# A change to a kernel

A Trainium2 kernel in Tile. Each change is traced through the code before it is run; then its result is given, and at the end why.

## The inputs

From the reference program:

~~~python
D_MODEL = 2048
BATCH = 1
SEQ = 256
DEPTH = 2
N_A_LAYERS = DEPTH // 2
N_B_LAYERS = DEPTH - N_A_LAYERS
NORM_EPS = 1e-6
RWKV_HEAD_SIZE = 64
RWKV_HEADS = D_MODEL // RWKV_HEAD_SIZE
DECAY_LORA = 96
AAA_LORA = 96
MV_LORA = 64
GN_EPS = 64e-5
NSA_HEADS = 16
NSA_GROUPS = 4
NSA_REP = NSA_HEADS // NSA_GROUPS
NSA_HEAD_DIM = D_MODEL // NSA_HEADS
NSA_WIDTH = NSA_HEADS * NSA_HEAD_DIM
KV_WIDTH = NSA_GROUPS * NSA_HEAD_DIM
N_BRANCH = 3
CMP_BLOCK = 32
CMP_STRIDE = 16
CMP_HIDDEN = 256
SEL_BLOCK = 64
SEL_TOP_N = 16
WINDOW = 512
Q_BLOCK = 64
ROPE_DIM = NSA_HEAD_DIM // 4
ROPE_THETA = 500000.0
NEG_INF = -1e30
FORCE_BONUS = 1e4
kernel_name = 'hybrid_rwkv7_nsa_yoco'
_drawn_inputs = setup_inputs
def setup_inputs(seed: int = 0) -> dict:
    key = jax.random.key(seed)
    ks = jax.random.split(key, 32)
    D = D_MODEL
    na, nb = N_A_LAYERS, N_B_LAYERS
    nv = max(na - 1, 0)
    nrm = lambda i, shape, s: jax.random.normal(ks[i], shape, jnp.float32) * s
    return {
        'x': nrm(0, (BATCH, SEQ, D), 1.0),
        'a_norm_g': 1.0 + nrm(1, (na, D), 0.02),
        'a_mu': jax.random.uniform(ks[2], (na, 6, D), jnp.float32),
        'a_w_rkvz': nrm(3, (na, 4, D, D), D ** -0.5),
        'a_w0': jax.random.uniform(ks[4], (na, D), jnp.float32, minval=-6.0, maxval=0.0),
        'a_w1': nrm(5, (na, D, DECAY_LORA), D ** -0.5),
        'a_w2': nrm(6, (na, DECAY_LORA, D), 0.1 * DECAY_LORA ** -0.5),
        'a_a0': nrm(7, (na, D), 0.1),
        'a_a1': nrm(8, (na, D, AAA_LORA), D ** -0.5),
        'a_a2': nrm(9, (na, AAA_LORA, D), 0.1 * AAA_LORA ** -0.5),
        'a_v0': nrm(10, (nv, D), 0.1),
        'a_v1': nrm(11, (nv, D, MV_LORA), D ** -0.5),
        'a_v2': nrm(12, (nv, MV_LORA, D), 0.1 * MV_LORA ** -0.5),
        'a_k_k': 0.85 + nrm(13, (na, D), 0.02),
        'a_k_a': 1.0 + nrm(14, (na, D), 0.02),
        'a_r_k': nrm(15, (na, RWKV_HEADS, RWKV_HEAD_SIZE), 0.1),
        'a_ln_g': 1.0 + nrm(16, (na, D), 0.02),
        'a_ln_b': nrm(17, (na, D), 0.02),
        'a_w_o': nrm(18, (na, D, D), D ** -0.5),
        'kv_norm_g': 1.0 + nrm(19, (D,), 0.02),
        'kv_w': nrm(20, (D, 6 * KV_WIDTH), D ** -0.5),
        'cmp_pe': nrm(21, (2, CMP_BLOCK, NSA_HEAD_DIM), 0.1),
        'cmp_w1': nrm(22, (2, CMP_BLOCK * NSA_HEAD_DIM, CMP_HIDDEN), (CMP_BLOCK * NSA_HEAD_DIM) ** -0.5),
        'cmp_w2': nrm(23, (2, CMP_HIDDEN, NSA_HEAD_DIM), CMP_HIDDEN ** -0.5),
        'b_norm_g': 1.0 + nrm(24, (nb, D), 0.02),
        'b_w_in': nrm(25, (nb, D, 2 * NSA_WIDTH + N_BRANCH * NSA_HEADS), D ** -0.5),
        'b_gate_b': nrm(26, (nb, N_BRANCH * NSA_HEADS), 0.1),
        'b_w_o': nrm(27, (nb, NSA_WIDTH, D), NSA_WIDTH ** -0.5),
        'final_g': 1.0 + nrm(28, (D,), 0.02),
    }
def setup_inputs(seed=0):
    import zlib
    import numpy as np
    out = dict(_drawn_inputs(seed))
    spreads = {}
    factors = {'a_norm_g': 2.949,
     'a_w1': 8.0,
     'a_w2': 8.0,
     'a_a0': 2.905,
     'a_a1': 3.117,
     'a_a2': 3.094,
     'a_k_k': 8.0,
     'a_k_a': 5.961,
     'a_ln_g': 6.762,
     'a_ln_b': 6.572,
     'kv_norm_g': 8.0,
     'cmp_pe': 3.892,
     'b_norm_g': 8.0,
     'b_gate_b': 8.0,
     'final_g': 2.738}
    for name, (base, spread) in spreads.items():
        noise = np.random.default_rng([zlib.crc32(name.encode()), seed]).standard_normal(out[name].shape)
        drawn = base * np.exp(spread * noise) if base else spread * noise
        out[name] = jnp.asarray(drawn.astype(out[name].dtype))
    for name, factor in factors.items():
        out[name] = (out[name] * factor).astype(out[name].dtype)
    return out
~~~

## The kernel

This version passes the check below. Parts that the changes do not touch are left out, as marked.

~~~python
import math
from contextlib import ExitStack
import numpy as np
import concourse.bass as bass
import concourse.tile as tile
from concourse import mybir
from concourse._compat import with_exitstack
F32 = mybir.dt.float32
F32R = mybir.dt.float32r
AF = mybir.ActivationFunctionType
OP = mybir.AluOpType
AX = mybir.AxisListType
PSUM = bass.MemoryType.PSUM
T, D, NK = 256, 2048, 16
LORA = 96
CH = 64
NCH = T // CH
DECAY = math.exp(-0.5)
NEG = -1e30
NCMP = 15
# ... lines 21 to 24 left out
def _layout():
# ... lines 26 to 28 left out
    f["ident"] = np.eye(128)
    f["bo"] = (p[:, None] // 64 == np.arange(2)[None])
    f["mi"] = (p % 64)[:, None] <= q[None]
    f["mst"] = (p % 64)[:, None] < q[None]
    f["rst"] = np.tile((np.arange(T) % CH != 0)[None], (128, 1))
    half_d = 16
    inv = (np.float32(500000.0) ** (-np.arange(half_d, dtype=np.float32) / np.float32(half_d))).astype(np.float32)
    pos = (np.arange(2)[None] * 128 + p[:, None]).astype(np.float32)
    ang = (pos[:, :, None] * inv[None, None]).astype(np.float32)
    f["cos"] = np.cos(ang.astype(np.float64)).reshape(128, 32)
    f["sin"] = np.sin(ang.astype(np.float64)).reshape(128, 32)
    angc = ((16.0 * (p % NCMP) + 31.0).astype(np.float32)[:, None] * inv[None]).astype(np.float32)
    f["ccos"] = np.cos(angc.astype(np.float64))
    f["csin"] = np.sin(angc.astype(np.float64))
    f["caus"] = np.where(p[None] <= p[:, None], 0.0, NEG)
    tt = np.arange(2)[None] * 128 + p[:, None]
    cend = 16 * np.arange(NCMP) + 31
    vis = cend[None, None] <= tt[:, :, None]
    f["vis"] = np.where(vis | ~vis.any(-1, keepdims=True), 0.0, NEG).reshape(128, 2 * NCMP)
    f["anyv"] = vis.any(-1)
    f["vm"] = [[(r // 64 == i) and (r % 64 // 16 in rows) for i in range(2) for rows in ((0, 2), (1,))] for r in range(128)]
    cols, parts, off = {}, [], 0
    for k, v in f.items():
        v = np.asarray(v, np.float32)
        cols[k] = (off, v.shape[1])
        parts.append(v)
        off += v.shape[1]
    return cols, np.ascontiguousarray(np.concatenate(parts, 1))
COLS, BLOB = _layout()
RAWB, AHEAD, SPLB = 5, 3, 2
HS, HSK = 300, 4
W1D, CXG = 5, 1
# ... lines 61 to 67 stand in the diff
PACES, PACE, HOLD = (0.0, 1.8, 0.9, 0.9), [0.0], [False]
FILL = (3, 4, 4, 0, 0, 5, 4, 0, 4, 0, 4, 4)
FILLO, LASTFILL = 4, 36
QZ = (0, 25, 24, 1, 2, 23, 22, 21, 3, 20, 19, 18, 4, 17, 16, 15, 14, 13, 12, 11, 10)
SQG, XPG, W2G = 0, 1, 0
ZB = 8
KS, KD = 3, 3
WARM, PRE, KM, MEN = (11, 5, 4, 4), 4, 4, "vsgp"
QTB, QB, PB, TB, OGB, RPB = 1, 8, 3, 3, 1, 1
OLG, VLG = 1, 0
TAILB = 0
AB = dict(PF=(3,4))
OTG = 0
RPG = 0
THB = 0
APOOL = 3
PRI = dict(chPE=0, chE=100, srPE=0, srE=0, skPE=0, skE=0, stE=0, atPE=1000, atE=0, cpPE=0, w=0, mx=0)
DV, DW, DK, DZ, DT, DL, DRM = 2000.0, 1000.0, 1400.0, 1200.0, 1000.0, 8000.0, 1300.0
class Sched:
    def __init__(self):
        self.t = 0.0
        self.bg = []
    def add(self, gen):
        self.bg.append([gen, self.t, None])
    def pump(self):
        for it in list(self.bg):
            if it[1] > self.t:
                continue
            if it[2] is not None and not it[2]():
                continue
            it[2] = None
# ... lines 99 to 125 left out
class Weights:
# ... lines 127 to 134 left out
    def add(self, ap, per, queue=True):
# ... lines 136 to 161 left out
    def low(self, n=99):
        while self.due and n:
            n -= 1
            lv, src, hv, eng = self.due.pop(0)
            eng.tensor_tensor(lv, src, hv.bitcast(F32), op=OP.subtract)
    def ensure(self, n):
        while self.split < min(n, len(self.order)):
# ... lines 169 to 174 left out
            src = self.raw[p][0][:, u * per:(u + 1) * per, :]
# ... lines 176 to 178 left out
            eng = self.nc.gpsimd if self.split in self.on_pool else self.nc.vector
            self.nc.scalar.activation(hv, src, AF.Copy)
            self.due.append((lv, src, hv, eng))
# ... lines 182 to 189 left out
def hybrid_kernel(ctx: ExitStack, tc: tile.TileContext, a: dict, out: bass.AP):
    nc = tc.nc
    V, S, G, PE = nc.vector, nc.scalar, nc.gpsimd, nc.tensor
    sch = Sched()
# ... lines 194 to 207 left out
    dram = ctx.enter_context(tc.tile_pool(name="dram", bufs=1, space=bass.MemoryType.DRAM))
# ... lines 209 to 216 left out
            pool.tile([128, 512 if kind == "bank" else 1024], F32, name=f"{kind}{n}", bufs=1)
# ... lines 218 to 226 left out
    vd = dram.tile([NK, 128, T], F32, name="vd")
    zd = dram.tile([NK, 128, T], F32, name="zd")
    def store_heads(d, nb, tt, t, eng):
        for i in range(2):
            dst = bass.AP(tensor=d.tensor, offset=d.offset + 4 * nb * 128 * T + (2 * tt + i) * CH,
                          ap=[[T, 64], [64 * T, 8], [1, 64]])
            eng.dma_start(dst, t[64 * i:64 * i + 64, :].rearrange("p (n d) -> p n d", d=64))
# ... lines 234 to 237 left out
    def by_rows(w, k0, nk, c0, cols):
        return w[k0 * 128:(k0 + nk) * 128, c0:c0 + cols].rearrange("(k p) c -> p k c", p=128)
    def rows(w, c0, cols, queue=True):
        return [u for k in range(0, NK, 2) for u in W.add(by_rows(w, k, 2, c0, cols), 1, queue)]
    def cols128(w, c0):
        for q in range(2):
            W.add(by_rows(w, 8 * q, 8, c0, 128), 4)
# ... lines 245 to 262 left out
    OSEQ = (("L", 0, 10), ("L", 10, 12), ("R", 0, 12), (1, 0, 12), ("L", 12, 14), ("R", 12, 14), (1, 12, 14), (2, 0, 14),
            ("L", 14, 16), ("R", 14, 16), (1, 14, 16), (2, 14, 16))
    ow = {nb: rows(a["a_w_o"][0], 512 * nb, 512, False) for nb in range(1, 4)}
    for n, side in enumerate("LR"):
        ow[side] = [u for k in range(0, NK, 4) for u in W.add(by_rows(a["a_w_o"][0], k, 4, 256 * n, 256), 2, False)]
    for nb, k0, k1 in OSEQ + ((3, 0, 16),):
        W.queue(ow[nb][k0 // 2:k1 // 2] if nb in ("L", "R") else ow[nb][k0:k1])
# ... lines 270 to 272 left out
    for j in range(2):
        rows(kvw, 512 * j, 512)
        w1 = [u for q in range(8) for u in W.add(by_rows(a["cmp_w1"][j], 4 * q, 4, 0, HID), 2, False)]
        for k, u in enumerate(rows(kvw, 1024 + 1024 * j, 512, False)):
# ... lines 277 to 279 left out
    for ph in QZ:
        if ph < 10:
            c0 = 128 * QB0[ph]
            rows(win, c0, 128 * QB0[ph - 1] - c0 if ph else 2096 - c0)
# ... lines 284 to 307 left out
    def load_x(tt, c0, c1):
        nc.sync.dma_start(xt[:, tt, c0:c1], a["x"][0, tt * 128:(tt + 1) * 128, c0:c1])
# ... lines 310 to 319 left out
    ident = C("ident")
# ... lines 321 to 340 left out
    def square(tt, c0, c1, i, eng):
        sl = xt[:, tt, c0:c1]
        if eng is S:
            S.activation(sq[:, :c1 - c0], sl, AF.Square, accum_out=ss[:, tt, i:i + 1])
        else:
            V.scalar_tensor_tensor(sqv[:, :c1 - c0], sl, 1.0, sl, op0=OP.mult, op1=OP.mult, accum_out=ss[:, tt, i:i + 1])
    def rstd0(tt):
        V.tensor_reduce(rs[:, tt, 0:1], ss[:, tt, :], axis=AX.X, op=OP.add)
# ... lines 349 to 368 left out
    def split_into(src, nm, k):
        h, l = ring(nm, k)
        S.activation(h, src, AF.Copy)
        V.tensor_tensor(l, src, h.bitcast(F32), op=OP.subtract)
# ... lines 373 to 380 left out
    def turn_x(kp):
        px = accp("tp")
        for tt in range(2):
            for i in range(2):
                PE.transpose(px[:, i * 256 + tt * 128:i * 256 + tt * 128 + 128],
                             xt[:, tt, (2 * kp + i) * 128:(2 * kp + i + 1) * 128], ident)
        return px
    warm = accp("warm")[:, :128]
    pp = accp("pp")
    def keep_warm(n, src=None):
        for _ in range(n):
            PE.matmul(warm, ones, ones if src is None else src, start=True, stop=True)
    def turn_half(px, tt, kp):
        for i in range(2):
            PE.transpose(px[kp][:, i * 256 + tt * 128:i * 256 + tt * 128 + 128],
                         xt[:, tt, (2 * kp + i) * 128:(2 * kp + i + 1) * 128], ident)
    def scale(tt, c0, c1):
        sl = xt[:, tt, c0:c1]
        V.tensor_scalar(sl, sl, rs[:, tt, 1:2], None, op0=OP.mult)
    def scale_s(tt, c0, c1):
        sl = xt[:, tt, c0:c1]
        S.activation(sl, sl, AF.Copy, scale=rs[:, tt, 1:2])
    def norm_x(k, px, eng):
        S.activation(xn[:, k, 1:], px, AF.Copy, scale=G_A[:, k:k + 1])
        eng.tensor_tensor(xx[:, k, :], xn[:, k, 0:T], xn[:, k, 1:], op=OP.subtract)
    startup = ExitStack()
    startup.enter_context(tc.manual_schedule(engines={dict(v=V, s=S, g=G, p=PE)[c].engine for c in MEN}))
    if True:
# ... lines 409 to 413 left out
        PE.transpose(pp[:, 0:128], prow[:, 0, :], ident)
# ... lines 415 to 422 left out
        scale(0, 0, 256)
# ... lines 424 to 432 left out
        def norm_half(tt):
            S.activation(xn[:, 0, 1 + 128 * tt:129 + 128 * tt], turned_x[0][:, 128 * tt:128 * tt + 128], AF.Copy, scale=G_A[:, 0:1])
# ... lines 435 to 448 left out
        scale(1, 0, 256)
# ... lines 450 to 466 left out
    def prep(kp):
        if kp == 2:
            banks(tp=(6,))
        px = turned_x[kp] if kp < 2 else turn_x(kp)
        for i in range(2) if kp else ():
            k = 2 * kp + i
            sl = px[:, i * 256:i * 256 + 256]
# ... lines 474 to 476 left out
    def prep_params():
        nc.sync.dma_start(cst[:, 128:], a["blob"][:, 128:])
        for n, v in enumerate((a["a_w0"][0], a["a_a0"][0], a["a_k_a"][0],
# ... lines 480 to 482 left out
        PE.transpose(pp[:, 0:128], prow[:, 1, :], ident)
# ... lines 484 to 489 left out
    def mixgen_v():
        yield lambda: "turned" in phase_done
        for k in range(2, NK):
# ... lines 493 to 500 left out
            if k == 3:
                for tt in range(2):
                    scale(tt, 1024, 1536)
# ... lines 504 to 558 left out
    def store_v(nb, ps):
        for tt in range(2):
            t = ph0.tile([128, 512], F32, name="vst", bufs=2)
            S.activation(t, ps[tt], AF.Copy)
            store_heads(vd, nb, tt, t, nc.sync)
    def phase_v():
        ps = [two() for _ in range(3)]
        lo = accp("lora")
        for q in range(4):
# ... lines 568 to 580 left out
            for i, nm in enumerate(("w", "a")):
# ... lines 582 to 593 left out
    def phase_z(nb):
        ps = two()
        yield from rows_block(ps, "z", 512)
        for tt in range(2):
            th = kph.tile([128, 512], F32, name="zth", bufs=2)
            S.activation(th, ps[tt], AF.Tanh, scale=0.5)
            S.activation(th, th, AF.Copy, scale=0.5, bias=0.5)
# ... lines 601 to 605 left out
    late = tc.alloc_tile_pool(name="late", bufs=1, side="right")
    kph = tc.alloc_tile_pool(name="kph", bufs=1)
    SPW = 512 + NCH * (CH + 1) + 256 + 256
# ... lines 609 to 619 left out
    c3 = lambda x: x.rearrange("p (c t) -> p c t", c=NCH)
    def stage_k(j):
        PE, V, S, G = Ranked(nc.tensor, "skPE"), Ranked(nc.vector, "skE"), Ranked(nc.scalar, "skE"), Ranked(nc.gpsimd, "skE")
# ... lines 623 to 626 left out
        BK = sp[:, 0:512].rearrange("p (c x t) -> p c x t", c=NCH, x=2)
        pp = sp[:, 512:512 + NCH * (CH + 1)].rearrange("p (c t) -> p c t", c=NCH)
        kr = sp[:, SPW - 512:SPW - 256]
        at = sp[:, SPW - 256:]
# ... lines 631 to 640 left out
        S.activation(sqk, pk, AF.Square, scale=KK[:, j:j + 1])
# ... lines 642 to 649 left out
        S.activation(thw, la[:, :256], AF.Tanh, scale=0.5, bias=W0H[:, j:j + 1])
        S.activation(tha, la[:, 256:], AF.Tanh, scale=0.5, bias=A0H[:, j:j + 1])
        V.tensor_scalar(sst, rn[:, 256:260].rearrange("p (a b) -> p a b", a=2), 1e-24, None, op0=OP.max)
        G.tensor_tensor(rnt, sst, half[:, 0:4].rearrange("p (a b) -> p a b", a=2), op=OP.pow)
        S.activation(thw, thw, AF.Copy, scale=0.5, bias=0.5)
# ... lines 655 to 660 left out
        for tt in range(2):
            PE.transpose(rn[:, tt * 128:(tt + 1) * 128], rnx[:, tt * 128:(tt + 1) * 128], ident)
        sch.t += 215
        G.memset(pp[:, :, 0:1], 1.0)
        S.activation(pp[:, :, 1:], c3(cum), AF.Exp, scale=-DECAY)
        pinv = tmp("pinv")
        S.activation(pinv, cum, AF.Exp, scale=DECAY)
        an, f = tmp("an"), tmp("f")
        S.activation(an, tha, AF.Copy, scale=-0.5, bias=-0.5)
        S.activation(f, tha, AF.Identity, scale=KAH[:, j:j + 1], bias=KAM[:, j:j + 1])
        V.tensor_tensor(f, ksb, f, op=OP.mult)
# ... lines 672 to 675 left out
        V.tensor_tensor(an, nk, an, op=OP.mult)
        S.activation(kr, f, AF.Copy, scale=RK[:, j:j + 1])
# ... lines 678 to 685 left out
        for c in range(NCH):
# ... lines 687 to 694 left out
        for odd in range(2):
            for q in range(2):
# ... lines 697 to 700 left out
                src = blocks[r0:r0 + 32].rearrange("p n (e s) -> p (n e) s", e=2) if q else blocks[r0:r0 + 32, :, 0:32]
                nc.sync.dma_start(dst, src)
# ... lines 703 to 712 left out
    def stage_t(b):
        PE, V, S, G = Ranked(nc.tensor, "stE"), Ranked(nc.vector, "stE"), Ranked(nc.scalar, "stE"), Ranked(nc.gpsimd, "stE")
        yield lambda: (8 * b + 7) in a1done and (b == 0 or "scan" in phase_done)
# ... lines 716 to 719 left out
        X = late.tile([128, 1024], F32, name="invX", bufs=1)
# ... lines 721 to 735 left out
        def view(t, r0, c0, n, step, rows, colsn, tr=False):
            base = t[:, r0, c0:c0 + 1]
            ap = [list(base.ap[0]), [step * 33, n], [32, rows], [1, colsn]]
            return bass.AP(tensor=base.tensor, offset=base.offset, ap=ap)
        for lv in (2, 4):
# ... lines 741 to 743 left out
            x = X[:, :n * lv * lv].rearrange("p (n i j) -> p n i j", n=n, i=lv)
            sh = [128, n, lv, lv]
            for k in range(lv):
                colA = view(A, lv, k, n, 2 * lv, lv, 1).to_broadcast(sh)
                rowT = view(Tm, k, 0, n, 2 * lv, 1, lv).to_broadcast(sh)
# ... lines 749 to 752 left out
            for k in range(lv):
                colT = view(Tm, lv, lv + k, n, 2 * lv, lv, 1).to_broadcast(sh)
# ... lines 755 to 759 left out
            V.tensor_copy(view(Tm, lv, 0, n, 2 * lv, lv, lv), m2)
        def dot(out, aa, bb, ni, nj, kk):
            x = X[:, :ni * nj * kk].rearrange("p (i j k) -> p i j k", i=ni, j=nj)
            m = 2 if b and ni * nj * kk > 512 else 1
            for i0, i1 in [(ni * n // m, ni * (n + 1) // m) for n in range(m)]:
# ... lines 765 to 772 left out
                V.tensor_reduce(out[:, i0:i1], x[:, i0:i1], axis=AX.X, op=OP.add)
# ... lines 774 to 777 left out
        for lv in (8, 16):
# ... lines 779 to 782 left out
            for g, o in enumerate(corner):
                turn(Tt[:, g * lv:g * lv + lv], Tm[:, o:o + lv, o:o + lv].rearrange("p k j -> p j k"))
            for g, o in enumerate(corner):
# ... lines 786 to 802 left out
    R = [slice(0, 64), slice(64, 128)]
    H = lambda x, h: R[h ^ x]
    NU = NK // 2
    Yb, SPL0 = [], []
    inverse = lambda d, u, q: bass.AP(tensor=d.tensor, offset=d.offset + (q * 64 + u // 2 * 8 + u % 2) * 1024,
                                      ap=[[32, 32], [2048, NCH], [1, 32]])
    slot = lambda c: c % 2 * 2 + c // 2
    def load_a(U, which="AT"):
        sch.require(lambda: "T" not in which or U // 4 in tdone)
        for x in range(2):
            for h in range(2):
                j, at = 2 * U + x, 64 * (h ^ x) + 32
                if "A" in which:
                    d = abdd[j // 8][1]
                    src = bass.AP(tensor=d.tensor, offset=d.offset + (j % 8 * 8 + h) * 2048, ap=[[32, 32], [4096, NCH], [1, 32]])
                    G.dma_start(A10[at:at + 32, x, :, 0:32], src)
                if "T" in which:
                    G.dma_start(T00[64 * h:64 * h + 32, x, :, 0:32], inverse(tnd[U // 4], (j % 8) * 2 + h, 0))
    def load_y(U, eng=G, qs=(1, 0)):
        sch.require(lambda: U // 4 in tdone)
        for q in qs:
            for x in range(2):
                for h in range(2):
                    at = 64 * (h ^ x) + 32 * q
                    eng.dma_start(Yb[U % 2][at:at + 32, x, :, 32 * q:32 * q + 32],
                                inverse(yvd[U // 4], ((2 * U + x) % 8) * 2 + h, q))
    def phase_z3():
        nonlocal A10, T00, vt, zt
        ps = two()
        for k in range(NK):
            yield from rows_step(ps, "z", k, W.get(), 512)
            used.add(("z", k))
            if k == ZHOOK:
                sch.require(lambda: len(a1done) == 16)
                kph.release()
                early = tc.alloc_tile_pool(name="early", bufs=1, side="right", reuse_waits="tile")
                early_pool.append(early)
                one = lambda name, shape: early.tile(shape, F32, name=name)
                SPL0.extend(one(f"spl0{x}", [128, SPW + 256]) for x in range(2))
                A10 = one("a10", [128, 2, NCH, 64])
                Yb.append(one("Yb0", [128, 2, NCH, 64]))
                T00, vt, zt = [one(n, [128, 2, NCH, 64]) for n in ("t00", "vt", "zt")]
                for t in (Yb[0], A10, T00):
                    G.memset(t, 0.0)
        for tt in range(2):
            th = (vt, zt)[tt].rearrange("p x c d -> p (x c d)")
            S.activation(th, ps[tt], AF.Tanh, scale=0.5)
            S.activation(th, th, AF.Copy, scale=0.5, bias=0.5)
            V.tensor_tensor(th, ps[tt], th, op=OP.mult)
            z3.append(th)
    for j in range(16):
        sch.add(stage_k(j))
    for b in range(2):
        sch.add(stage_t(b))
    for nm, i in ZK:
        sch.run((phase_z3() if i == 3 else phase_z(i)) if nm == "z" else phase_k(i))
    phase_done.update(("z", "k"))
    sch.require(lambda: "mixed" in phase_done and len(a1done) == 16)
    ph1.release()
    scan = tc.alloc_tile_pool(name="scan", bufs=1, reuse_waits="tile")
    psum.release()
    psum = open_psum((("bank", 0), ("bank", 1), ("pair", 2), ("pair", 0), ("pair", 1)))
    banks(acc=(0, 1))
    rps = [accp() for _ in range(2)]
# ... lines 867 to 873 stand in the diff
    BKT = [[one(f"bkt{i}{x}", [128, NCH - 1, 2, 64]) for x in range(2)] for i in range(2)]
    mb = one("mb", [128, 2, T])
    ones2 = one("ones2", [128, 2])
    PCH, PBK, OU, GY, GS, AT, XS, STA, SST, NRM = [{} for _ in range(10)]
    mm = dict(stop=True, skip_group_check=True)
    each = [(x, h) for x in range(2) for h in range(2)]
    in_order = ExitStack()
    in_order.enter_context(tc.manual_schedule(engines={e.engine for e in (PE, V, S, G, nc.sync)}))
    SPLIT = (0, 256, 512, 772, 1028, SPW)
    def load_spl(U, pieces=range(10)):
        if len(pieces) == 10:
            for x in range(2):
                nc.sync.dma_start(SPL[U % 2][x][:, :SPW], spd[2 * U + x])
            return
        for i in pieces:
            x, c0, c1 = i // 5, SPLIT[i % 5], SPLIT[i % 5 + 1]
            nc.sync.dma_start(SPL[U % 2][x][:, c0:c1], spd[2 * U + x][:, c0:c1])
# ... lines 891 to 897 stand in the diff
            for i, v in enumerate((a["a_ln_g"][0], a["a_ln_b"][0])):
                src = bass.AP(tensor=v.tensor, offset=v.offset + U * 256 + x * 128 + h * 64, ap=[[0, 64], [256, nu], [1, 64]])
                nc.sync.dma_start(gb[H(x, h), i, x:2 * nu:2], src)
    def load_rows(t, d, U):
        flat = t.rearrange("p x c d -> p x (c d)")
        nc.sync.dma_start(flat[:, 0], d[2 * U])
        for h in range(2):
            nc.sync.dma_start(flat[H(1, h), 1], d[2 * U + 1, R[h]])
    def parts(U, x):
        t = SPL[U % 2][x]
        return (t[:, 0:512].rearrange("p (c x t) -> p c x t", c=NCH, x=2),
                t[:, 512:512 + NCH * (CH + 1)].rearrange("p (c t) -> p c t", c=NCH),
                t[:, SPW - 512:SPW - 256],
                t[:, SPW - 256:].rearrange("p (x c t) -> p x c t", x=2, c=NCH))
    def scale_r(U, x):
        if x == 0:
            PCH[U] = scan.tile([128, 2, NCH], F32, name="pc", bufs=3)
        BK, pp, kr, ar = parts(U, x)
        pr = mb[:, x]
        S.activation(pr, rps[x][:, 256:512], AF.Copy)
        V.tensor_tensor(pr, rps[x][:, 0:256], pr, op=OP.add)
        V.tensor_tensor(ar[:, 1], c3(pr), pp[:, :, 1:], op=OP.mult)
        V.tensor_tensor(mb[:, x], pr, kr, op=OP.mult)
        G.tensor_copy(PCH[U][:, x], pp[:, :, CH])
        G.tensor_tensor(ARS[U % 2][x], ar[:, :, 1:, :],
                        pp[:, None, 0:NCH - 1, CH:CH + 1].to_broadcast([128, 2, NCH - 1, CH]), op=OP.mult)
    def prep(step, U):
        if step == "G":
            GY[U] = pair_tile(2).rearrange("p (x c) -> p x c", x=2)
            gp = GY[U][:, :, 0:128].rearrange("p x (c t) -> p x c t", c=NCH)
            for c in range(NCH):
                for x, h in each:
                    PE.matmul(gp[R[h], x, c, :], A10[H(x, h), x, c, :], Yb[U % 2][H(x, h), x, c, 32:64], start=True, **mm)
            gs = scan.tile([128, 2, NCH, 32], F32, name="gs", bufs=1)
# ... lines 932 to 934 left out
        elif step == "Y":
            yp = GY[U][:, :, 128:256].rearrange("p x (c t) -> p x c t", c=NCH)
            for c in range(NCH):
                for x, h in each:
                    PE.matmul(yp[H(x, h), x, c, :], T00[R[h], x, c, :], GS[U][R[h], x, c, :], start=True, **mm)
            for h in range(2):
                lo = slice(64 * h, 64 * h + 32)
                S.activation(Yb[U % 2][lo, :, :, 32:64], yp[lo], AF.Copy)
            sch.t += 550
        elif step[0] == "B":
            x = int(step[1])
            BK = parts(U, x)[0]
            bt = rps[0] if U else PBK[1][:, 512 * x:512 * x + 512]
            for c in range(NCH - 1):
                PE.transpose(bt[:, c * 128:c * 128 + 128], BK[:, c].rearrange("p x t -> p (x t)"), ident)
            S.activation(BKT[U % 2][x], bt[:, :384].rearrange("p (c h k) -> p c h k", c=NCH - 1, h=2), AF.Copy)
            sch.t += 300
        elif step[0] == "A":
            x = int(step[1])
            if x == 0:
                AT[U] = (pair_tile(2), rps[1])
            both, m = AT[U]
            BK, pp, kr, ar = parts(U, x)
            for c in range(NCH):
                o = x * 256 + c * 64
                for e in range(2):
                    for h in range(2):
                        k = h ^ e
                        PE.matmul(both[R[k], h * 512 + o:h * 512 + o + 64], BK[R[h], c, k, :], ar[R[h], 1, c, :], start=True, **mm)
                for h in range(2):
                    PE.matmul(m[R[h], o:o + 64], BK[R[h], c, h, :], ar[R[h], 0, c, :], start=True, **mm)
            sch.t += 900
        else:
            both, m = AT[U]
            i = int(step[1])
            out, src, mask = ((AMR[U % 2][:, i], both[:, 512 * i:512 * i + 512], "mi") if i < 2 else (AMA[U % 2], m, "mst"))
            V.tensor_tensor(out.rearrange("p x c t -> p (x c) t"), src.rearrange("p (n t) -> p n t", t=64),
                            C(mask)[:, None, :].to_broadcast([128, 2 * NCH, 64]), op=OP.mult)
    def view(U, c0, n):
        return PBK[U].rearrange("p (x c) -> p x c", x=2)[:, :, c0:c0 + n]
# ... lines 975 to 993 stand in the diff
            X = scan.tile([128, 2, 64], F32, name="X", bufs=2)
            S.activation(X, px, AF.Copy)
            XS[U] = X
            sch.t += 350
        elif p == 1:
# ... lines 999 to 1012 stand in the diff
                else:
                    V.tensor_tensor(nxt, SST[U][1], pS, op=OP.add)
                dec = None
                if c < NCH - 2:
                    dec = scan.tile([128, 2, 64], F32, name="sP", bufs=2)
                    for x in range(2):
                        S.activation(dec[:, x], nxt[:, x], AF.Copy, scale=PCH[U][:, x, c:c + 1])
                SST[U] = (nxt, dec)
            sch.t += 700
# ... lines 1022 to 1046 stand in the diff
        elif step == "v":
            (V if U == NU - 1 else G).tensor_tensor(vt[:, xs], vt[:, xs], bon[:, xs, :, None].to_broadcast([128, xs.stop - xs.start, NCH, 64]), op=OP.mult)
        elif step == "b":
            (V if U == NU - 1 else G).tensor_tensor(vt[:, xs], vt[:, xs], wide(1), op=OP.add)
        elif step == "g":
            V.tensor_tensor(O[:, xs], O[:, xs], wide(0), op=OP.mult)
        elif step == "+":
            V.tensor_tensor(O[:, xs], O[:, xs], vt[:, xs], op=OP.add)
        elif step == "z":
            V.tensor_tensor(O[:, xs], O[:, xs], zt[:, xs], op=OP.mult)
# ... lines 1057 to 1069 stand in the diff
            mixed[("y", 2 * U + x)] = (yh, yl)
        for x, (yh, yl) in enumerate(made):
            V.tensor_tensor(yl, yt[x], yh.bitcast(F32), op=OP.subtract)
        sch.t += 350
    ops = {}
    def half_step(o, k, wh, wl):
        mh, ml = need(("y", k))
        for tt in range(2):
            ts = slice(tt * 128, tt * 128 + 128)
            oo = o[:, tt * 256:tt * 256 + 256]
            kw = dict(skip_group_check=True)
            PE.matmul(oo, mh[:, ts], wh, start=k == 0 and tt == 0, stop=False, **kw)
            PE.matmul(oo, mh[:, ts], wl, start=False, stop=False, **kw)
            PE.matmul(oo, ml[:, ts], wh, start=False, stop=k == NK - 1, **kw)
            yield 3 * N256
    def o_part(nb, k0, k1):
        if nb not in ops:
            if nb in (1, 2):
                both = pair_tile(4 - 2 * nb)
                ops[nb] = [both[:, 512 * x:512 * x + 512] for x in range(2)]
            elif nb == 3:
                ops[nb] = [accp("acc") for _ in range(2)]
            else:
                ops[nb] = accp("acc")
        if nb in ("L", "R"):
            for k in range(k0, k1, 2):
                wh, wl = W.get()
                for i in range(2):
                    yield from half_step(ops[nb], k + i, wh[:, i, :], wl[:, i, :])
            if nb == "R" and 0 not in ops:
                ops[0] = [[ops[s][:, tt * 256:tt * 256 + 256] for s in "LR"] for tt in range(2)]
# ... lines 1101 to 1132 left out
    phase_done.add("scan")
    sch.pump()
    load_a(0, "T")
    load_v(0, G)
    fill(10)
    G.memset(ones2, 1.0)
    G.memset(Yb[1], 0.0)
    load_y(1)
    fill(8)
    load_spl(1)
    fill(8)
    PBK[1] = pair_tile(1)
    for step in PROLOGUE:
        if isinstance(step, int):
            fill(step)
        elif step[0] == "V":
            PACE[0] = 0.0
            for _ in range(int(step[1:])):
                sch.pump()
        elif step[0] == "R":
            scale_r(0, int(step[1]))
        elif step == "I":
            phase_done.add("inv")
            PACE[0] = PACES[0]
        else:
            prep(step, 0)
            if step == "Y":
                load_a(1)
    for U in range(NU):
        PBK[U] = pair_tile(U % 2)
        P = U - 1
        PACE[0] = PACES[min(U + 1, 3)]
# ... lines 1165 to 1177 stand in the diff
                if U + 1 < NU:
                    load_v(U + 1)
            if U == 0 and v == 2:
                PACE[0] = 0.0
                for _ in range(9):
                    sch.pump()
                PACE[0] = PACES[1]
            if v < 10 and U + 2 < NU:
                load_spl(U + 2, (v,))
            if v == 1 and U + 1 < NU:
                scale_r(U + 1, 0)
            if v == 6 and U + 1 < NU:
                scale_r(U + 1, 1)
            if U:
                for step in NORM.get(v, ()):
                    finish(P, step)
            for step in AUX.get(v, ()):
                if step == "T":
                    if U:
                        turn_y(P)
                elif U + 1 < NU:
                    prep(step, U + 1)
            if v == 3 and U == 0:
                for tt in range(2):
                    store_heads(zd, 3, tt, z3[tt], G)
            if v > 7 and U == 0:
                load_gb(0, 6, each[v - 8:v - 7])
            if v == 10 and U in (2, 3, 4, 5):
                load_gb(6, 2, each[U - 2:U - 1])
            if v == 5 and U + 2 < NU:
# ... lines 1208 to 1210 left out
            if v == 8:
                load_rows(vt, vd, U)
            if v == 9:
                load_rows(zt, zd, U)
            fill(FILLO if U + 1 == NU else FILLL[v] if U + 2 == NU else FILL[v])
            sch.pump()
    U = NU - 1
    fill(6)
    finish(U, "nmr")
    halves = [slice(x, x + 1) for x in range(2)]
    for x in range(2):
        finish(U, ("04", "48")[x])
        for step in "vbg+z":
            if step == "g":
                fill(4)
            finish(U, step, halves[x])
# ... lines 1227 to 1236 left out
    def open_kv():
        nonlocal bp, kvp, xlp, ssh, rsh
        scan.release()
# ... lines 1240 to 1248 left out
    def rstd(ss, rs, tt):
        V.tensor_reduce(rs[:, tt, 0:1], ss[:, tt, :], axis=AX.X, op=OP.add)
        V.tensor_scalar(rs[:, tt, 0:1], rs[:, tt, 0:1], 1.0 / D, 1e-6, op0=OP.mult, op1=OP.add)
        G.tensor_tensor(rs[:, tt, 1:2], rs[:, tt, 0:1], half[:, 0:1], op=OP.pow)
    def residual(nb, ps):
        xl = xlp.tile([128, 2, 512], F32, name="xl", bufs=3)
        nc.sync.dma_start(xl, a["x"][0][:, nb * 512:(nb + 1) * 512].rearrange("(a p) c -> p a c", p=128))
        for tt in range(2):
            pieces = ps[tt] if isinstance(ps[tt], list) else [ps[tt]]
            n = 512 // len(pieces)
            for i, piece in enumerate(pieces):
# ... lines 1260 to 1265 left out
    def turn_h(nb, xl):
        for kp in range(2):
            pt = accp("tp")
            for i in range(2):
                for tt in range(2):
                    PE.transpose(pt[:, i * 256 + tt * 128:i * 256 + tt * 128 + 128],
                                 xl[:, tt, (2 * kp + i) * 128:(2 * kp + i + 1) * 128], ident)
            sch.t += 430
            for i in range(2):
                k = nb * 4 + 2 * kp + i
                src = pt[:, i * 256:i * 256 + 256]
                for nm, gg in (("kv", KVG), ("u", BG)):
# ... lines 1278 to 1282 left out
                    S.activation(h, src, AF.Copy, scale=gg[:, k:k + 1])
                    V.scalar_tensor_tensor(l, src, gg[:, k:k + 1], h.bitcast(F32), op0=OP.mult, op1=OP.subtract)
# ... lines 1285 to 1307 left out
    def rope(t, g, cos, sin, pool, eng, bufs=2):
# ... lines 1309 to 1313 left out
        eng.tensor_tensor(w[0], x1, cb, op=OP.mult)
        eng.tensor_tensor(w[1], x2, sb, op=OP.mult)
        eng.tensor_tensor(w[2], x2, cb, op=OP.mult)
        eng.tensor_tensor(w[3], x1, sb, op=OP.mult)
        eng.tensor_tensor(x1, w[0], w[1], op=OP.subtract)
        eng.tensor_tensor(x2, w[2], w[3], op=OP.add)
# ... lines 1320 to 1325 left out
    PE.transpose(pt0[:, 0:64], perow, ident[:64, :64])
    V.tensor_copy(peT, pt0[:, 0:64])
    cmpx = {}
    def kv_k(which, t):
        rope(t, GRP, C("cos"), C("sin"), kvp, V)
        for gp in range(2):
            pt = accp("tp")
            for i in range(2):
                for tt in range(2):
                    PE.transpose(pt[:, i * 256 + tt * 128:i * 256 + tt * 128 + 128], t[:, tt, 2 * gp + i, :], ident)
            S.activation(KT[:, 2 * gp:2 * gp + 2, :, which * 128:which * 128 + 128],
                         pt.rearrange("p (g s t) -> p g s t", g=2, s=2), AF.Copy)
    def kv_c(j, t):
        CXE = G if CXG else V
        hl = [kvp.tile([128, 16, 2, GRP, NCMP], F32R, name=f"cx{v}", bufs=1) for v in range(2)]
        for gp in range(2):
            pt = accp("tp")
            for i in range(2):
                for tt in range(2):
                    PE.transpose(pt[:, i * 256 + tt * 128:i * 256 + tt * 128 + 128], t[:, tt, 2 * gp + i, :], ident)
            for v in range(2):
                tmp = kvp.tile([128, 16, 2, NCMP], F32, name="cxt", bufs=2)
                src = pt.rearrange("p (g c i) -> p i g c", g=2, i=16)[:, :, :, v:v + NCMP]
                for i in range(2):
                    V.tensor_tensor(tmp[:, :, i, :], src[:, :, i, :],
# ... lines 1351 to 1355 left out
    def phase_kv(n, j=None):
# ... lines 1357 to 1368 left out
        for tt in range(2):
            S.activation(t[:, tt].rearrange("p g d -> p (g d)"), ps[tt], AF.Copy, scale=RS[tt])
# ... lines 1371 to 1376 left out
    def compress(j, o):
        PE, V, S, G = Ranked(nc.tensor, "cpPE"), Ranked(nc.vector, "cpPE"), Ranked(nc.scalar, "cpPE"), Ranked(nc.gpsimd, "cpPE")
# ... lines 1379 to 1381 left out
        for m in range(2):
            PE.transpose(pt[:, m * 128:m * 128 + 120], t[:, m * 128:(m + 1) * 128], ident[:120, :120])
# ... lines 1384 to 1389 left out
        S.activation(th, hs, AF.Tanh, scale=0.5)
        V.tensor_scalar(th, th, 0.5, 0.5, op0=OP.mult, op1=OP.add)
        V.tensor_tensor(hs, hs, th, op=OP.mult)
        yield 0.0
        o2 = accp("tp")
        if j == 0:
# ... lines 1396 to 1403 left out
            PE.transpose(o3[:, :60], kc[:60, 0, 0, :], ident[:60, :60])
# ... lines 1405 to 1427 left out
    at = tc.alloc_tile_pool(name="attn", bufs=1)
# ... lines 1429 to 1436 left out
    for tt in range(2):
        rb = at.tile([128, 128], F32, name="rb", bufs=1)
        V.tensor_copy(rb, RS[tt].to_broadcast([128, 128]))
        PE.transpose(pr[:, tt * 128:(tt + 1) * 128], rb, ident)
# ... lines 1441 to 1445 left out
    def phase_q(n):
# ... lines 1447 to 1453 left out
        for tt in range(2):
            S.activation(t[:, tt], ps[tt][:, :128 * nh].rearrange("p (g d) -> p g d", g=nh), AF.Copy, scale=rsq[:, tt:tt + 1])
            if n == 0:
                gl = at.tile([128, 48], F32, name="gl", bufs=2)
                V.scalar_tensor_tensor(gl, ps[tt][:, 128 * nh:nc_], RS[tt], gbias, op0=OP.mult, op1=OP.add)
                S.activation(gl, gl, AF.Tanh, scale=0.5)
# ... lines 1460 to 1465 left out
        for g in range(nh)[::-1]:
            pt = accp("PT")[:, :T]
            for tt in range(2):
                PE.transpose(pt[:, tt * 128:tt * 128 + 128], t[:, tt, g, :], ident)
# ... lines 1470 to 1474 left out
    def phase_z(h):
# ... lines 1476 to 1489 left out
        V.tensor_tensor(z, z, RST, op=OP.mult)
        S.activation(th, z, AF.Tanh, scale=0.5)
        V.scalar_tensor_tensor(z, th, 1.0, z, op0=OP.add, op1=OP.mult)
# ... lines 1493 to 1502 left out
    def weigh(h):
        PE, V, S, G = Ranked(nc.tensor, "atPE"), Ranked(nc.vector, "atE"), Ranked(nc.scalar, "atE"), Ranked(nc.gpsimd, "atE")
# ... lines 1505 to 1510 left out
        parts = list(enumerate(((qh, kh), (qh, kl), (ql, kh))))
# ... lines 1512 to 1526 left out
        V.tensor_tensor(vA, vA, cb, op=OP.add)
        V.tensor_tensor(vc, vc, C("vis").rearrange("p (x c) -> p x c", x=2), op=OP.add)
        V.tensor_reduce(mx[:, 0, 0:2], vA, axis=AX.X, op=OP.max, negate=True)
        V.tensor_reduce(mx[:, :, 2], vc, axis=AX.X, op=OP.max, negate=True)
        V.tensor_tensor(vD, vD, cb, op=OP.add)
# ... lines 1532 to 1536 left out
        c0 = 64 * (h % 2)
        Pc = pcs[:, :, c0 + 32:c0 + 32 + NCMP].bitcast(F32)
        for x in range(2):
            S.activation(P0[:, x], vA[:, x], AF.Exp, bias=mx[:, 0, x:x + 1], accum_out=sm[:, 0, x:x + 1])
        for t in range(2):
            S.activation(Pc[:, t], vc[:, t], AF.Exp, bias=mx[:, t, 2:3], accum_out=sm[:, t, 2:3])
        for x in range(2):
            S.activation(P1[:, x].rearrange("p (s t) -> p s t", s=2), vB[:, x], AF.Exp,
                         bias=mx[:, 1, x:x + 1], accum_out=sm[:, 1, x:x + 1])
# ... lines 1546 to 1553 left out
        S.activation(pcs[:, :, c0:c0 + 32].rearrange("p t (d c) -> p t d c", d=2)[:, :, :, 0:NCMP],
                     Pc[:, :, None, :].to_broadcast([128, 2, 2, NCMP]), AF.Copy)
        V.tensor_tensor(pcs[:, :, c0 + 32:c0 + 32 + NCMP], Pc, pcs[:, :, c0:c0 + NCMP].bitcast(F32), op=OP.subtract)
        yield 600.0
        return P0, P1, pcs
    def attend(p):
        PE, V, S, G = Ranked(nc.tensor, "atPE"), Ranked(nc.vector, "atE"), Ranked(nc.scalar, "atE"), Ranked(nc.gpsimd, "atE")
# ... lines 1561 to 1567 left out
        def turned(pieces, exact=False):
            pt = accp("PT")
            for i, piece in enumerate(pieces):
                PE.transpose(pt[:, i * 128:(i + 1) * 128], piece, ident)
# ... lines 1572 to 1649 left out
    def accumulate(tt, ps, c0, cols, i):
        hv = h2[:, tt, c0:c0 + cols]
        V.tensor_tensor(hv, ps, hv, op=OP.add)
        scr = fin.tile([128, 512], F32, name="scr", bufs=2)
        S.activation(scr[:, :cols], hv, AF.Square, scale=D ** -0.5, accum_out=ssf[:, tt, i:i + 1])
        (G if i < 4 else V).tensor_tensor(hv if i < 3 else h3[:, tt, c0 - 1536:c0 - 1536 + cols], hv, fg[:, c0:c0 + cols], op=OP.mult)
    def finish(tt):
        V.tensor_reduce(rsh[:, tt, 0:1], ssf[:, tt, :], axis=AX.X, op=OP.add)
        G.tensor_tensor(rsh[:, tt, 1:2], rsh[:, tt, 0:1], half[:, 0:1], op=OP.pow)
        for i, (c0, c1) in enumerate(((0, 256), (256, 512), (512, 1024), (1536, 2048), (1024, 1536))):
            hv = h2[:, tt, c0:c1] if i != 3 else h3[:, tt, :]
            if i in (1, 3):
                S.activation(hv, hv, AF.Copy, scale=RS[tt])
            else:
                V.tensor_scalar(hv, hv, RS[tt], None, op0=OP.mult)
            (nc.scalar if i == 3 else nc.sync).dma_start(out[0, tt * 128:(tt + 1) * 128, c0:c1], hv)
    def phase_bo():
# ... lines 1667 to 1683 left out
        for tt in range(2):
# ... lines 1685 to 1694 left out
            finish(tt)
# ... lines 1696 to 1718 left out
~~~

## The check

Each version is built for the chip and then run in the instruction-level simulator with its race detector on. The run must end, and the outputs must be finite and agree with the reference within bounds. A version can fail by a data race, a semaphore race, a deadlock, NaN or inf, wrong values, a read of memory that it has not written, or a refusal by the build. The simulator fills memory that was never written with NaN and refuses most reads of bytes that still belong to an earlier tile. Tile gives a tile its slot at its first write; tiles of one tag take their slots in the order in which the code first writes them, while other ready work may be reordered; a deadlock over slots is found when the kernel is built.

## Change 1, to the kernel above

~~~diff
--- before.py
+++ after.py
@@ -61,7 +61,7 @@
 KPO = 3
 KLAG = 2
 AUX = {2: ("B0",), 3: ("G",), 4: ("B1", "Y"), 7: ("A0",), 9: ("A1",), 10: ("T", "M2"), 11: ("M0", "M1")}
-NORM = {1: ("nmr", "02"), 4: ("v", "b", "24"), 5: ("46",), 6: ("68",), 7: ("g",), 8: ("+", "z")}
+NORM = {0: ("s0", "s1"), 1: ("s2", "s3"), 2: ("rg",), 4: ("nmr", "02", "24", "v"), 5: ("46", "b"), 6: ("68",), 7: ("g",), 8: ("+", "z")}
 FILLL = (3, 4, 4, 0, 0, 5, 4, 0, 4, 0, 4, 4)
 PROLOGUE = ("R0", "R1", 6, "G", "B0", 4, "I", "Y", "B1", 2, "A0", 2, "A1", "M2", "M0", "M1", "V5", 2)
 ZHOOK = 9
@@ -867,7 +867,7 @@
     one = lambda name, shape: scan.tile(shape, F32, name=name)
     SPL = [SPL0, [one(f"spl1{x}", [128, SPW + 256]) for x in range(2)]]
     Yb.append(one("Yb1", [128, 2, NCH, 64]))
-    UV = [one(f"uv{i}", [128, 2, NCH, 2, 64]) for i in range(2)]
+    UV = [one(f"uv{i}", [128, 2, 2, NCH, 64]) for i in range(2)]
     AMA = [one(f"ama{i}", [128, 2, NCH, 64]) for i in range(2)]
     AMR = [one(f"amr{i}", [128, 2, 2, NCH, 64]) for i in range(2)]
     ARS = [[one(f"ars{i}{x}", [128, 2, NCH - 1, 64]) for x in range(2)] for i in range(2)]
@@ -891,7 +891,7 @@
     def load_v(U, eng=nc.sync):
         for x in range(2):
             for h in range(2):
-                eng.dma_start(UV[U % 2][R[h], 1 - x, :, h, :], vd[2 * U + x, R[h], :].rearrange("p (c d) -> p c d", c=NCH))
+                eng.dma_start(UV[U % 2][R[h], 1 - x, h], vd[2 * U + x, R[h], :].rearrange("p (c d) -> p c d", c=NCH))
     gb = one("gb", [128, 2, 12, 64])
     def load_gb(U, nu, part):
         for x, h in part:
@@ -975,19 +975,19 @@
     def removal(U, c):
         uv, px = UV[U % 2], view(U, 0, 64)
         for x, h in each:
-            PE.matmul(px[H(x, h), x], AMA[U % 2][R[h], x, c, :], uv[R[h], 1 - x, c, h, :], start=True, **mm)
+            PE.matmul(px[H(x, h), x], AMA[U % 2][R[h], x, c, :], uv[R[h], 1 - x, h, c, :], start=True, **mm)
     def phase(U, c, p):
         uv, px, pu, pS = UV[U % 2], view(U, 0, 64), view(U, 64, 64), view(U, 128, 64)
         O = view(U, 192 + 64 * c, 64)
         st = SST[U][0] if c else None
         if p == 0:
-            removal(U, c)
             if c == 0:
                 for i in range(NCH):
                     for x, h in each:
                         o = x * 512 + 448 + 2 * i
-                        PE.matmul(PBK[U][H(x, h), o:o + 2], mb[R[h], x, 64 * i:64 * i + 64], ones2[R[h]], start=False, **mm)
-            else:
+                        PE.matmul(PBK[U][H(x, h), o:o + 2], mb[R[h], x, 64 * i:64 * i + 64], ones2[R[h]], start=True, **mm)
+            removal(U, c)
+            if c:
                 for k, o in enumerate((px, O)):
                     for x, h in each:
                         PE.matmul(o[H(x, h), x], ARS[U % 2][x][R[h], k, c - 1, :], st[R[h], x, :], start=False, **mm)
@@ -999,14 +999,14 @@
             for x, h in each:
                 PE.matmul(pu[R[1 - h], 1 - x], Yb[U % 2][H(x, h), x, slot(c), :], XS[U][H(x, h), x, :], start=False, **mm)
             for h in range(2):
-                S.activation(uv[R[1 - h], :, c, h, :], pu[R[1 - h]], AF.Copy)
+                S.activation(uv[R[1 - h], :, h, c, :], pu[R[1 - h]], AF.Copy)
             sch.t += 200
         else:
             for x, h in each:
-                PE.matmul(O[H(x, h), x], AMR[U % 2][:, h, x, c, :], uv[:, 1 - x, c, h, :], start=False, **mm)
+                PE.matmul(O[H(x, h), x], AMR[U % 2][:, h, x, c, :], uv[:, 1 - x, h, c, :], start=False, **mm)
             if c < NCH - 1:
                 for x, h in each:
-                    PE.matmul(pS[R[h], x], BKT[U % 2][x][:, c, h, :], uv[:, 1 - x, c, h, :], start=False, **mm)
+                    PE.matmul(pS[R[h], x], BKT[U % 2][x][:, c, h, :], uv[:, 1 - x, h, c, :], start=False, **mm)
                 nxt = scan.tile([128, 2, 64], F32, name="S", bufs=3)
                 if c == 0:
                     V.tensor_copy(nxt, pS)
@@ -1022,25 +1022,34 @@
     def stats(U, c):
         if c == 0:
             STA[U] = (scan.tile([128, 2, 4, 6], F32, name="sta", bufs=2), scan.tile([128, 2, 4, 2], F32, name="mv", bufs=2))
-        sta = STA[U][0]
+        src = view(U, 192 + 64 * c, 64) if U == NU - 1 else OU[U][:, :, 64 * c:64 * c + 64]
         for x in range(2):
-            V.bn_stats(sta[:, x, c, :], view(U, 192 + 64 * c, 64)[:, x])
+            V.bn_stats(STA[U][0][:, x, c, :], src[:, x])
     def finish(U, step, xs=slice(0, 2)):
+        if step == "copy":
+            OU[U] = scan.tile([128, 2, 264], F32, name="O", bufs=1)
+            whole = PBK[U].rearrange("p (x c) -> p x c", x=2)[:, :, 192:456]
+            if U == NU - 1:
+                S.activation(OU[U][:, :, 256:264], whole[:, :, 256:264], AF.Copy)
+            else:
+                S.activation(OU[U], whole, AF.Copy)
+            return
+        if step[0] == "s":
+            stats(U, int(step[1]))
+            return
         sta, mv = STA[U]
         if step == "rg":
             rg = scan.tile([128, 2, 4], F32, name="rg", bufs=2)
-            NRM[U] = (rg, scan.tile([128, 2, 4], F32, name="nmr", bufs=2), scan.tile([128, 2, 4], F32, name="bon", bufs=2))
-            OU[U] = scan.tile([128, 2, NCH, 64], F32, name="O", bufs=1)
+            NRM[U] = (rg, scan.tile([128, 2, 4], F32, name="nmr", bufs=2))
             V.tensor_tensor(mv, sta[:, :, :, 1:3], sta[:, :, :, 4:6], op=OP.add)
             V.tensor_tensor(rg, sta[:, :, :, 1], sta[:, :, :, 4], op=OP.subtract)
             V.scalar_tensor_tensor(rg, rg, 16.0, rg, op0=OP.mult, op1=OP.mult)
             V.tensor_tensor(rg, rg, mv[:, :, :, 1], op=OP.add)
             V.tensor_scalar(rg, rg, 1.0 / 64.0, 64e-5, op0=OP.mult, op1=OP.add)
             G.tensor_tensor(rg, rg, half[:, 0:8].rearrange("p (a b) -> p a b", a=2), op=OP.pow)
-            S.activation(NRM[U][2], view(U, 448, 8)[:, :, 0:8:2], AF.Copy)
             return
-        rg, nmr, bon = NRM[U]
-        O = OU[U]
+        rg, nmr = NRM[U]
+        O, bon = OU[U][:, :, 0:256].rearrange("p x (c d) -> p x c d", c=NCH), OU[U][:, :, 256:264:2]
         wide = lambda i: gb[:, i, 2 * (U % 6) + xs.start:2 * (U % 6) + xs.stop, None, :].to_broadcast([128, xs.stop - xs.start, NCH, 64])
         if step == "nmr":
             V.scalar_tensor_tensor(nmr, mv[:, :, :, 0], -0.5, rg, op0=OP.mult, op1=OP.mult)
@@ -1057,13 +1066,13 @@
         else:
             for n in range(int(step[0]), int(step[1])):
                 x, i = n // 4, n % 4
-                S.activation(O[:, x, i, :], view(U, 192 + 64 * i, 64)[:, x], AF.Identity, scale=rg[:, x, i:i + 1], bias=nmr[:, x, i:i + 1])
+                S.activation(O[:, x, i, :], view(U, 192 + 64 * i, 64)[:, x] if U == NU - 1 else O[:, x, i, :], AF.Identity, scale=rg[:, x, i:i + 1], bias=nmr[:, x, i:i + 1])
     def turn_y(U):
         yt = [PBK[U][:, x * 512:x * 512 + 256] for x in range(2)]
         for i in range(NCH):
             for x, h in each:
                 r = H(x, h)
-                PE.matmul(yt[x][R[h], i * 64:i * 64 + 64], OU[U][r, x, i, :], ident[r, r], start=True, **mm)
+                PE.matmul(yt[x][R[h], i * 64:i * 64 + 64], OU[U][r, x, 64 * i:64 * i + 64], ident[r, r], start=True, **mm)
         made = [ring("y", 2 * U + x) for x in range(2)]
         for x, (yh, yl) in enumerate(made):
             S.activation(yh, yt[x], AF.Copy)
@@ -1165,13 +1174,15 @@
         for v in range(12):
             HOLD[0] = U > 0 and v in (0, 1, 2, 11)
             phase(U, v // 3, v % 3)
-            if v % 3 == 2:
+            if v % 3 == 2 and U == NU - 1:
                 stats(U, v // 3)
             sch.pump()
             if v == 10 and U + 2 < NU:
                 load_y(U + 2, qs=(1,))
             if v == 11:
-                finish(U, "rg")
+                finish(U, "copy")
+                if U == NU - 1:
+                    finish(U, "rg")
             if v == 0:
                 if U and U + 1 < NU:
                     load_y(U + 1, qs=(0,))
~~~

### Trace

1. Hunks in order.
- `NORM`: steps `s0..s3` and `rg` now run for P = U-1 at v = 0, 1, 2; `nmr` moves to v=4 and `b` to v=5.
- `UV` tiles become [128, 2, h, c, 64]; `load_v` destination becomes `[R[h], 1 - x, h]`.
- `removal` and `phase` take the new index order; the c=0 bonus matmuls move before `removal` with `start=True`.
- `stats` reads SBUF `OU` except for the last unit.
- `finish` gains "copy" and "s"; tile `O` becomes [128, 2, 264]; tag `bon` goes and `bon` becomes a strided view of `OU`.
- The normalising activation works in place except for the last unit; `turn_y` takes 64-column slices.
- Driver: `stats` inline only for U=7; at v=11 "copy" runs, then "rg" only for U=7.

2. UV indices. Load for x=0, h=1: destination `UV[R[1], 1, 1]` is [64, 4, 64]; the source rearranged with c=4 is [64, 4, 64]. `removal` reads `uv[R[h], 1 - x, h, c, :]`, which is that block at c. The u half is written by `uv[R[1 - h], :, h, c, :]` from `pu[R[1 - h]]`, both [64, 2, 64]. The readers `uv[:, 1 - x, h, c, :]` take 128 partitions: R[h] carries v and R[1-h] carries u for the same h and c. The phase-2 reads follow the phase-1 write for the same c. Load and copy halves are disjoint partitions within a given h, as in the former layout. `load_v(U + 1)` at v=0 targets the other parity buffer, whose last readers are in unit U-1 v=11. Every printed use of `UV` is converted.

3. Does the reordering of start flags lose an accumulation? Each view of `PBK[U]` is one bank per x: px 0:64, pu 64:128, pS 128:192, O 192:448, bonus 448:456. At c=0, bonus i=0 with start clears the bits of bank x on quadrants of H(x,h), then writes columns 448:450. i=1 clears again and writes 450:452, up to i=3 at 454:456. The Trainium skill (PSUM) states that only bits are cleared, bytes stay. So all eight columns hold data. `removal` then clears again and overwrites px. Bits of pu, pS and O(0) are clear, so the first start=False writes overwrite: the same state as when removal came first. H(x,0) and H(x,1) are different halves of a bank, so neither touches the other's quadrants.

4. Middle trip c=1: `removal` clears, px is written with bits set; ARS with k=0 adds to px, k=1 overwrites O(1) at 256:320. Phase 1 overwrites pu. Phase 2 adds AMR to O(1), pS is overwritten and added to `SST[U][1]` by V. c=3: the same without pS. The bonus columns get no later write, so their cleared bits never matter. The bonus needs `mb` for unit U: for U=0 `scale_r` is in the prologue, for U≥1 at v=1 and 6 of the unit before. `scale_r(U + 1, 0)` overwrites `mb[:,0]` at v=1, after the v=0 matmuls. Ordered by tile dependencies.

5. "copy" at v=11: `whole` is columns 192:456 of both banks, shape [128, 2, 264]. Written by then: O(0..3) covers 192:448, O(3) in `phase(U, 3, 2)` just before; bonus covers 448:456 including the odd columns. So no unwritten word is read. The source spans two banks in one ScalarE read; the Trainium skill (advanced details) says trn2 can read multiple banks with one instruction. PSUM to SBUF in fp32, legal for ScalarE.

6. Does the single `O` slot block? `OU[U]` is first written at v=11 of U. The last accesses of `OU[U-1]` are the matmuls of `turn_y(P)` at v=10 of U, from `AUX[10]`, emitted before v=11. The prior order put the first write later, in the next unit; the new earlier write still follows the readers. In the manual order S waits on PE for an instruction already issued ahead, and PE does not wait on S for this slot. No cycle. For U=0 there is no predecessor.

7. Statistics for P<7. At U=1: v=0 `finish(0,"s0")` reaches `stats(0,0)`, which makes STA[0] and reads `OU[0][:, :, 0:64]`, written by the copy in the previous unit. s1 at v=0, s2 and s3 at v=1, so `sta` is complete when "rg" sums it at v=2. The return for "copy" and "s" stands before `sta, mv = STA[U]`, so no missing key arises. "rg" sets NRM[0]; "nmr" at v=4 precedes "02" and "24" in the same tuple. "46" v=5, "68" v=6, "g" v=7, "+" and "z" v=8: each norm activation precedes the gain.

8. Does an in-place activation damage a later reader? Stats finished at v=1, activations start at v=4 and rewrite only 0:256. Input and output are the same element range on ScalarE, elementwise, so nothing is shifted. `bon` is columns 256, 258, 260, 262, the duplicates of bonus 448+2i; none is rewritten. GpSimd reads `bon` from SBUF, legal, as a [128, 2, 4, 64] broadcast with steps 264, 2, 0.

9. `vt` for P is loaded at v=8 of unit P, after the older "+" in that same v; used by "v" at v=4 and "b" at v=5, "+" at v=8, before `load_rows(vt, vd, U)`. `gb`: first use at U=1 v=5, loads at U=0 v=8..11. The overwriting loads begin at U=2 v=10, after P=1 finished "g" at v=7. At U=6 P=5 uses columns 10, 11; at U=7 P=6 uses columns 0, 1, loaded in U=2..5. Closed.

10. Last unit U=7. v=0..2 still process P=6; at v=2 `stats(7,0)` makes the second `sta`/`mv` pair, bufs=2, while `rg` of 6 reads STA[6]. Both fit; STA[5] is long read. At v=11 the copy writes only 256:264, then "rg" uses four PSUM-read statistics from v=2, 5, 8, 11. In the tail "nmr", then "04" and "48" read PSUM (`U == NU - 1`) and write 0:256 before "g". So every part of `OU[7]` is written before its read. `stats` does not evaluate `OU[7]`, as the conditional takes the view.

11. `turn_y` writes 0:256 of PBK[P]; O and bonus of P already sit in SBUF. `OU[U][r, x, 64 * i:64 * i + 64]` is [64, 64], the former `[r, x, i, :]`. The tail lines 1227 to 1236 are left out; whether they index `OU` directly is not visible.

12. Space: `O` grows from 2048 to 2112 bytes, +64; the removed `bon` had two buffers of 32 bytes, -64. Net zero; `UV` is unchanged.

13. Weighing: nothing found leads to a fault. The riskiest new access is the wide ScalarE copy of 192:456 with the repeated start flags over the bonus columns; it is closed by the bonus loop filling 448:456 and by clears that leave data alone. The second is the one-slot `O`, closed by `turn_y(P)` at v=10. The forecast is that the version passes, with a small reserve for the unseen tail lines.

Verdict before the run: it passes the check (chance of passing: 90 in 100).

### Result

The version passed the check.

## Why change 1 passed

A near version failed with a data race:

~~~text
PsumBankConflict: PSUM bank conflict (core 0): PE WRITE(pair0_5049) and the earlier PE WRITE(pair0_5049) both use PSUM bank 5, partitions 64-95, and nothing orders them: the earlier instruction is PE instruction #2099 and engine PE is only synchronized with PE instructions through #2034. PSUM collision: two Tensor Engine matmuls from different row tiles (stationary operands at SBUF partitions 64 and 0, tiling mode 64x64) write the same PSUM bank quadrant (partitions 64-127 and 64-127) without ordering. The PE array runs different row tiles of one tiling mode concurrently; on trn2 this is NRT error 1004 (PSUM_COLLISION) at 4 or more fp32 columns per matmul and silently wrong sums at 1-2 colum [cut]
~~~

From that version to this one (the hunks that bear on the fault; 10 others are left out):

~~~diff
--- before.py
+++ after.py
@@ -971,34 +971,26 @@
             V.tensor_tensor(out.rearrange("p x c t -> p (x c) t"), src.rearrange("p (n t) -> p n t", t=64),
                             C(mask)[:, None, :].to_broadcast([128, 2 * NCH, 64]), op=OP.mult)
-    def view_o(U, c):
-        return PBK[U][:, 0:512].rearrange("p (x c) -> p x c", x=2)[:, :, 64 * c:64 * c + 64]
     def view(U, c0, n):
-        return PBK[U][:, 512:896].rearrange("p (x c) -> p x c", x=2)[:, :, c0:c0 + n]
-    def sums(U):
-        for i in range(NCH):
-            for x, h in each:
-                o = 896 + 8 * x + 2 * i
-                PE.matmul(PBK[U][H(x, h), o:o + 2], mb[R[h], x, 64 * i:64 * i + 64], ones2[R[h]], start=True, **mm)
-        sch.t += 300
+        return PBK[U].rearrange("p (x c) -> p x c", x=2)[:, :, c0:c0 + n]
     def removal(U, c):
         uv, px = UV[U % 2], view(U, 0, 64)
         for x, h in each:
-            PE.matmul(px[H(x, h), x], AMA[U % 2][R[h], x, c, :], uv[R[h], 1 - x, c, h, :], start=x == 0, **mm)
+            PE.matmul(px[H(x, h), x], AMA[U % 2][R[h], x, c, :], uv[R[h], 1 - x, h, c, :], start=True, **mm)
     def phase(U, c, p):
         uv, px, pu, pS = UV[U % 2], view(U, 0, 64), view(U, 64, 64), view(U, 128, 64)
-        O = view_o(U, c)
+        O = view(U, 192 + 64 * c, 64)
         st = SST[U][0] if c else None
         if p == 0:
             if c == 0:
-                sums(U)
+                for i in range(NCH):
+                    for x, h in each:
+                        o = x * 512 + 448 + 2 * i
+                        PE.matmul(PBK[U][H(x, h), o:o + 2], mb[R[h], x, 64 * i:64 * i + 64], ones2[R[h]], start=True, **mm)
             removal(U, c)
             if c:
-                for x, h in each:
-                    PE.matmul(px[H(x, h), x], ARS[U % 2][x][R[h], 0, c - 1, :], st[R[h], x, :], start=False, **mm)
+                for k, o in enumerate((px, O)):
+                    for x, h in each:
+                        PE.matmul(o[H(x, h), x], ARS[U % 2][x][R[h], k, c - 1, :], st[R[h], x, :], start=False, **mm)
             X = scan.tile([128, 2, 64], F32, name="X", bufs=2)
-            S.activation(X, px, AF.Copy)
-            if c:
-                for x, h in each:
-                    PE.matmul(O[H(x, h), x], ARS[U % 2][x][R[h], 1, c - 1, :], st[R[h], x, :], start=x == 0, **mm)
             S.activation(X, px, AF.Copy)
             XS[U] = X
~~~

The easiest place to break is PE row tiles. The bonus, `removal` and `ARS` matmuls take their stationary operand from one half `R[h]` and write `H(x, h)`: for x=0, h=1 rows 64-127 write partitions 64-127, and for x=1, h=0 rows 0-63 write the same partitions. Both in one bank would collide, since the PSUM page says different row tiles may not access one bank at the same time.

`return PBK[U].rearrange("p (x c) -> p x c", x=2)[:, :, c0:c0 + n]` prevents it: x=0 uses the first 512 columns and x=1 the second. The bonus matmuls follow with `o = x * 512 + 448 + 2 * i`. Each half of a bank then gets one 64-row tile, also for `pu`: its swapped `1 - x` and `R[1 - h]` give the same pairing.

The near version put x=0 and x=1 together, in `PBK[U][:, 512:896]` and in `o = 896 + 8 * x + 2 * i`. Its message names stationary partitions 64 and 0 writing partitions 64-127 of bank 5 in pair0. The pair is likely in `sums(0)`, the first such group; the message does not name the line. The split also stood before the change, and the new `start=True` bonus writes keep it.

The trace in hindsight. The forecast was right. Step 3 carries most of it: one bank per x, clears that leave bytes alone, and bonus columns 448:456 filled before `removal`. It noted that `H(x,0)` and `H(x,1)` are different halves, but never asked which stationary rows write each half, so the risk the near version met was left untested, also for `pu`. Steps 5 to 8 rightly close the copy, the one-buffer `O` and the in-place scaling. Step 11 left the tail lines open; the pass settles in the simulator that they agree with the new `O` shape. Step 5's two-bank read also passed there. Neither is settled on a chip by this run.

To carry over. When 64-row matmuls are re-laid or reordered in PSUM, list for each bank and partition half the stationary start partition of every unordered writer in the same tiling mode; two different row tiles of one tiling mode there collide, even on disjoint columns.
